# A change to a kernel

A Trainium2 kernel in raw Bass. Each change is traced through the code before it is run; then its result is given, and at the end why.

## The inputs

From the reference program:

~~~python
D_MODEL = 1024
BATCH = 1
SEQ = 2048
DEPTH = 1
DEC_BATCH = 1
DEC_SEQ = 32
PAST_LEN = 1024
CHUNK = 64
MIX_WIDTH = D_MODEL
MLSTM_WIDTH = MIX_WIDTH // 2
MLSTM_HEADS = 4
QK_DIM = MLSTM_WIDTH // MLSTM_HEADS
V_DIM = MLSTM_WIDTH // MLSTM_HEADS
ATT_WIDTH = MIX_WIDTH - MLSTM_WIDTH
ATT_HEADS = 8
ATT_HEAD_DIM = ATT_WIDTH // ATT_HEADS
KV_HEADS = 2
GQA_GROUP = ATT_HEADS // KV_HEADS
WINDOW = 128
WINDOW_CHUNKS = WINDOW // CHUNK
D_FF = 4 * D_MODEL
PLE_DIM = 256
EPS = 1e-6
PROJ_SIZES = (MLSTM_WIDTH, MLSTM_WIDTH, MLSTM_WIDTH, MLSTM_WIDTH, MLSTM_HEADS, MLSTM_HEADS,
              ATT_WIDTH, KV_HEADS * ATT_HEAD_DIM, KV_HEADS * ATT_HEAD_DIM)
PROJ_WIDTH = sum(PROJ_SIZES)
kernel_name = "hymba_mlstm_swa_sink_alibi_stream_step"
_drawn_inputs = setup_inputs
def setup_inputs(seed: int = 0) -> dict:
    key = jax.random.key(seed)
    ks = jax.random.split(key, 24)
    nrm = lambda k, shape, scale: jax.random.normal(k, shape, jnp.float32) * scale
    w_keep = min(WINDOW, PAST_LEN)
    return {
        "x_prompt": nrm(ks[0], (BATCH, SEQ, D_MODEL), 1.0),
        "x_sample": nrm(ks[1], (DEC_BATCH, DEC_SEQ, D_MODEL), 1.0),
        "cache_swa_k": nrm(ks[2], (DEPTH, DEC_BATCH, w_keep, KV_HEADS, ATT_HEAD_DIM), 1.0),
        "cache_swa_v": nrm(ks[3], (DEPTH, DEC_BATCH, w_keep, KV_HEADS, ATT_HEAD_DIM), 1.0),
        "state_mlstm_c": nrm(ks[4], (DEPTH, DEC_BATCH, MLSTM_HEADS, QK_DIM, V_DIM), 0.1),
        "state_mlstm_n": nrm(ks[5], (DEPTH, DEC_BATCH, MLSTM_HEADS, QK_DIM), 0.1),
        "state_mlstm_m": nrm(ks[6], (DEPTH, DEC_BATCH, MLSTM_HEADS), 1.0),
        "p_prompt": nrm(ks[7], (DEPTH, BATCH, SEQ, PLE_DIM), 1.0),
        "p_sample": nrm(ks[8], (DEPTH, DEC_BATCH, DEC_SEQ, PLE_DIM), 1.0),
        "g_mix": 1.0 + nrm(ks[9], (DEPTH, D_MODEL), 0.02),
        "w_in": nrm(ks[10], (DEPTH, D_MODEL, PROJ_WIDTH), D_MODEL ** -0.5),
        "b_igate": nrm(ks[11], (DEPTH, MLSTM_HEADS), 0.1),
        "b_fgate": 3.0 + nrm(ks[12], (DEPTH, MLSTM_HEADS), 0.1),
        "g_head": 1.0 + nrm(ks[13], (DEPTH, MLSTM_WIDTH), 0.02),
        "attn_sinks": nrm(ks[14], (DEPTH, ATT_HEADS), 0.5),
        "w_out": nrm(ks[15], (DEPTH, MIX_WIDTH, D_MODEL), MIX_WIDTH ** -0.5),
        "g_mlp": 1.0 + nrm(ks[16], (DEPTH, D_MODEL), 0.02),
        "w_up": nrm(ks[17], (DEPTH, D_MODEL, D_FF), D_MODEL ** -0.5),
        "w_down": nrm(ks[18], (DEPTH, D_FF, D_MODEL), D_FF ** -0.5),
        "g_ple": 1.0 + nrm(ks[19], (DEPTH, D_MODEL), 0.02),
        "w_ple_gate": nrm(ks[20], (DEPTH, D_MODEL, D_MODEL), D_MODEL ** -0.5),
        "w_ple_proj": nrm(ks[21], (DEPTH, PLE_DIM, D_MODEL), PLE_DIM ** -0.5),
        "g_final": 1.0 + nrm(ks[22], (D_MODEL,), 0.02),
    }
def setup_inputs(seed=0):
    import zlib
    import numpy as np
    out = dict(_drawn_inputs(seed))
    spreads = {}
    factors = {'g_head': 7.795, 'attn_sinks': 8.0, 'g_mlp': 3.424, 'g_ple': 8.0, 'g_final': 2.821}
    for name, (base, spread) in spreads.items():
        noise = np.random.default_rng([zlib.crc32(name.encode()), seed]).standard_normal(out[name].shape)
        drawn = base * np.exp(spread * noise) if base else spread * noise
        out[name] = __import__('jax').numpy.asarray(drawn.astype(out[name].dtype))
    for name, factor in factors.items():
        out[name] = (out[name] * factor).astype(out[name].dtype)
    return out
~~~

## The kernel

This version passes the check below. Parts that the changes do not touch are left out, as marked.

~~~python
from contextlib import ExitStack
from typing import NamedTuple
import concourse.bass as bass
from concourse import mybir
F32 = mybir.dt.float32
F32R = mybir.dt.float32r
ALU = mybir.AluOpType
ACT = mybir.ActivationFunctionType
AX = mybir.AxisListType
P = 128
D = 1024
KC = D // P
SEQ, DEC = 2048, 32
NT = SEQ // P
TOK = SEQ + DEC
HEADS, QK = 4, 128
# ... lines 17 to 19 left out
Q_COL = GATE_COL + 2 * HEADS
AH, KVH, HD = 8, 2, 64
GRP = AH // KVH
# ... lines 23 to 25 left out
FF = 4 * D
PLE = 256
EPS = 1e-6
MASKED = -1e30
MLP_BLOCK = 256
NB = 512
# ... lines 32 to 35 left out
def tile_at(i, slot):
    return Tile(i, slot, DEC if isinstance(i, int) and i == NT else P)
def reached(eng, sem, count):
    if isinstance(count, int) and count <= 0:
        return
    eng.wait_ge(sem, count)
def all_of(eng, sem, i, per=1):
    reached(eng, sem, (i + 1) * per)
def slot_loaded(eng, sems, t):
    reached(eng, sems[t.slot], t.i * 8 + 16 - 8 * t.slot)
def rounds(eng, body, last):
    for r in range(3):
        body(r, r % 2)
    with eng.Fori(0, (NT - 6) // 2) as turn:
        body(turn * 2 + 3, 1)
        body(turn * 2 + 4, 0)
    for r in range(NT - 3, last + 1):
        body(r, r % 2)
def exists(i):
    return not isinstance(i, int) or 0 <= i <= NT
def split_product(eng, out, lhs, rhs, chunks, first=True, last=True):
    (lh, ll), (rh, rl) = lhs, rhs
    for k in chunks:
        f, e = first and k == chunks[0], last and k == chunks[-1]
        eng.matmul(out, lh(k), rh(k), start=f, stop=False)
        eng.matmul(out, lh(k), rl(k), start=False, stop=False)
        ins = eng.matmul(out, ll(k), rh(k), start=False, stop=e)
    return ins
def token_rows(eng, i, n):
    return slice(i * P, i * P + n) if isinstance(i, int) else bass.ds(eng.snap(i * P), n)
def norm_rows(dve, sem, rooted, i, x, gain, out, stats, ms):
    base = i * NORM
    groups = 2 * D // NB
    for c in range(D // NB):
        ins = dve.bn_stats(stats[:, c, :], x[:, c * NB:(c + 1) * NB])
    ins.then_inc(sem, 1)
    by_group = stats.rearrange("p c (g s) -> p (c g) s", s=3)
    mean, spread = by_group[:, :, 1], by_group[:, :, 2]
    dve.wait_ge(sem, base + 1)
    dve.tensor_tensor(ms[:, 0:groups], mean, mean, ALU.mult).then_inc(sem, 1)
    dve.wait_ge(sem, base + 2)
    dve.scalar_tensor_tensor(ms[:, 0:groups], ms[:, 0:groups], float(D // groups), spread, ALU.mult, ALU.add).then_inc(sem, 1)
    dve.wait_ge(sem, base + 3)
    dve.reduce_sum(ms[:, 4:5], ms[:, 0:groups], AX.X).then_inc(sem, 1)
    dve.wait_ge(sem, base + 4)
    dve.tensor_scalar(ms[:, 5:6], ms[:, 4:5], 1.0 / D, EPS, ALU.mult, ALU.add).then_inc(sem, 1)
    all_of(dve, rooted, i)
    dve.scalar_tensor_tensor(out, x, ms[:, 6:7], gain, ALU.mult, ALU.mult).then_inc(sem, 1)
# ... lines 84 to 89 stand in the diff
    pool.wait_ge(made, 1)
    pool.affine_select(out=ident, in_=ident, compare_op=ALU.not_equal, fill=1.0, base=0,
                       pattern=[[-1, P]], channel_multiplier=1).then_inc(made, 1)
def mlstm_phase(nc, x_prompt, x_sample, g_mix, w_in, b_igate, b_fgate, g_head, state_c, state_n, state_m,
                mixed, out_c, out_n, out_m):
    MC = Q_COL
    PIECES = 4
    PC = MC // PIECES
    with ExitStack() as ctx:
        def sb(name, shape, dt=F32):
            return ctx.enter_context(nc.sbuf_tensor("m_" + name, shape, dt))
        def ps(name, shape):
            return ctx.enter_context(nc.psum_tensor("m_" + name, shape, F32))
        def sem(name):
            return ctx.enter_context(nc.semaphore("m_" + name))
        w_hi, w_lo = sb("w_hi", [P, KC, MC], F32R), sb("w_lo", [P, KC, MC], F32R)
        w_raw = sb("w_raw", [P, 2, PC])
        x = sb("x", [P, 2, D])
        hT_hi, hT_lo = sb("hT_hi", [P, 2, KC, P], F32R), sb("hT_lo", [P, 2, KC, P], F32R)
        gmix = sb("gmix", [P, D])
        q, k = sb("q", [P, 2, MW]), sb("k", [P, 2, MW])
# ... lines 111 to 117 left out
        ident = sb("ident", [P, P])
# ... lines 119 to 125 left out
        cols = sb("cols", [P, 16])
        stats, ms = sb("stats", [P, 2, 6]), sb("ms", [P, 8])
        minus_half = sb("minus_half", [P, HEADS])
# ... lines 129 to 139 left out
        ident_made, consts_in, const_sb, dec_in = sem("ident_made"), sem("consts_in"), sem("const_sb"), sem("dec_in")
        w_in_sem, w_hi_made, w_lo_made = [sem("w_raw0"), sem("w_raw1")], sem("w_hi_made"), sem("w_lo_made")
        x_in, normed, h_turned = [sem("x_in0"), sem("x_in1")], sem("normed"), sem("h_turned")
        h_hi, h_lo, rooted, heads_rooted = sem("h_hi"), sem("h_lo"), sem("rooted"), sem("heads_rooted")
        gates_ps, gates_sb, rows_ps, row_step, row_act = (sem(n) for n in ("gates_ps", "gates_sb", "rows_ps", "row_step", "row_act"))
        q_ps, k_ps, v_ps, o_ps = (sem(n) for n in ("q_ps", "k_ps", "v_ps", "o_ps"))
        q_sb, k_sb, v_sb, o_sb = (sem(n) for n in ("q_sb", "k_sb", "v_sb", "o_sb"))
        cols_ps, cols_sb, masked, decayed = (sem(n) for n in ("cols_ps", "cols_sb", "masked", "decayed"))
        qk_turned, qT_sb, kT_sb, q_scaled, k_scaled = (sem(n) for n in ("qk_turned", "qT_sb", "kT_sb", "q_scaled", "k_scaled"))
        qs_turned, qsT_sb, scores_ps, state_ps = (sem(n) for n in ("qs_turned", "qsT_sb", "scores_ps", "state_ps"))
        weighted, C_made, C_moved, num_ps, squared, fin_step, out_done, state_out = (
            sem(n) for n in ("weighted", "C_made", "C_moved", "num_ps", "squared", "fin_step", "out_done", "state_out"))
# ... lines 152 to 155 left out
        def _(sp):
            sp.dma_start(x[:, 0, :], x_prompt[0:P, :]).then_inc(x_in[0], 16)
            sp.dma_start(x[:, 1, :], x_prompt[P:2 * P, :]).then_inc(x_in[1], 16)
            sp.dma_start(gmix[:], g_mix.partition_broadcast(P)).then_inc(consts_in, 16)
            sp.dma_start(gbias[:, 0:1], b_igate.rearrange("(h a) -> h a", a=1)).then_inc(consts_in, 16)
            sp.dma_start(gbias[:, 1:2], b_fgate.rearrange("(h a) -> h a", a=1)).then_inc(consts_in, 16)
            sp.dma_start(ghead[:], g_head.partition_broadcast(P)).then_inc(consts_in, 16)
# ... lines 163 to 165 left out
            for n in range(PIECES * KC):
                c, col, raw = n // PIECES, n % PIECES * PC, n % 2
                reached(sp, w_lo_made, n - 1)
                sp.dma_start(w_raw[:, raw, :], w_in[c * P:(c + 1) * P, col:col + PC]).then_inc(w_in_sem[raw], 16)
            def body(r, slot):
                j = r - 1
                if exists(r + 2):
                    nxt = tile_at(r + 2, slot)
                    src = x_sample if nxt.n < P else x_prompt[token_rows(sp, nxt.i, P), :]
                    all_of(sp, h_turned, r)
                    sp.dma_start(x[0:nxt.n, nxt.slot, :], src).then_inc(x_in[nxt.slot], 16)
                if exists(j):
                    t = tile_at(j, 1 - slot)
                    dst = mixed[token_rows(sp, j, t.n), :]
                    all_of(sp, fin_step, j, FIN_STEPS)
                    sp.dma_start(dst, heads_out[0:t.n, :]).then_inc(out_done, 16)
                if isinstance(j, int) and j >= NT - 1:
                    which = j - (NT - 1)
                    all_of(sp, C_made, j)
                    all_of(sp, row_step, j, ROW_STEPS)
                    n = tile_at(j, 0).n
                    sp.dma_start(out_c[which].rearrange("h d v -> d h v"), C_new[:, :, 0:QK]).then_inc(state_out, 16)
                    sp.dma_start(out_n[which].rearrange("h d -> d h"), C_new[:, :, QK], allow_slow_non_contiguous=True).then_inc(state_out, 16)
                    sp.dma_start(out_m[which].rearrange("(h a) -> h a", a=1), m_rows[:, j % 2, n - 1:n]).then_inc(state_out, 16)
            rounds(sp, body, NT + 1)
            sp.wait_ge(out_done, 16 * (NT + 1))
            sp.wait_ge(state_out, 16 * 6)
        @block.gpsimd
        def _(pool):
# ... lines 195 to 199 left out
            pool.memset(minus_half[:], -0.5).then_inc(ident_made, 1)
            pool.wait_ge(ident_made, 5)
            def root(t):
                norm_root(pool, normed, rooted, t.i, ms[0:t.n], minus_half[0:t.n, 0:1])
            root(tile_at(0, 0))
            root(tile_at(1, 1))
            def body(r, slot):
                if exists(r + 2):
                    root(tile_at(r + 2, slot))
                if exists(r - 1):
                    m = tile_at(r - 1, 1 - slot).n
                    reached(pool, fin_step, (r - 1) * FIN_STEPS + 6)
                    pool.tensor_tensor(fin[0:m, 3, :], fin[0:m, 6, :], minus_half[0:m, :], ALU.pow).then_inc(heads_rooted, 1)
            rounds(pool, body, NT + 1)
        @block.scalar
        def _(act):
            def split_h(t):
                all_of(act, h_turned, t.i)
                all_of(act, o_ps, t.i - 2)
                act.activation(hT_hi[:, t.slot, :, 0:t.n], turned[:, :, 0:t.n], ACT.Copy).then_inc(h_hi, 1)
            split_h(tile_at(0, 0))
            for n in range(PIECES * KC):
                c, col, raw = n // PIECES, n % PIECES * PC, n % 2
                act.wait_ge(w_in_sem[raw], 16 * (n // 2 + 1))
                act.activation(w_hi[:, c, col:col + PC], w_raw[:, raw, :], ACT.Copy).then_inc(w_hi_made, 1)
# ... lines 225 to 370 left out
        def _(dve):
            def norm(t):
                slot_loaded(dve, x_in, t)
                xt = x[0:t.n, t.slot, :]
                norm_rows(dve, normed, rooted, t.i, xt, gmix[0:t.n, :], xt, stats[0:t.n], ms[0:t.n])
# ... lines 376 to 390 left out
            for n in range(PIECES * KC):
                c, col, raw = n // PIECES, n % PIECES * PC, n % 2
# ... lines 393 to 488 left out
def attention_phase(nc, x_prompt, x_sample, g_mix, w_in, sinks, w_out, cache_k, cache_v, mixed, x_mid,
                    out_k, out_v):
    QKV = AW + 2 * KVW
    PREV, CUR = 0, 1
    SCALE = HD ** -0.5
    with ExitStack() as ctx:
        def sb(name, shape, dt=F32):
            return ctx.enter_context(nc.sbuf_tensor("a_" + name, shape, dt))
        def ps(name, shape):
            return ctx.enter_context(nc.psum_tensor("a_" + name, shape, F32))
        def sem(name):
            return ctx.enter_context(nc.semaphore("a_" + name))
        def sems(names):
            return [sem(n) for n in names.split()]
        wa_hi, wa_lo = sb("wa_hi", [P, KC, QKV], F32R), sb("wa_lo", [P, KC, QKV], F32R)
        wo_hi, wo_lo = sb("wo_hi", [P, KC, D], F32R), sb("wo_lo", [P, KC, D], F32R)
        w_raw = sb("w_raw", [P, 2, D])
        x, x_sum = sb("x", [P, 2, D]), sb("x_sum", [P, 2, D])
        gmix = sb("gmix", [P, D])
        hT_hi, hT_lo = sb("hT_hi", [P, 2, KC, P], F32R), sb("hT_lo", [P, 2, KC, P], F32R)
# ... lines 509 to 522 left out
        ident = sb("ident", [P, P])
        stats, ms, minus_half = sb("stats", [P, 2, 6]), sb("ms", [P, 8]), sb("minus_half", [P, 1])
# ... lines 525 to 528 left out
        made, consts_in, const_sb, cache_turned, cache_out, last_out = sems("made consts_in const_sb cache_turned cache_out last_out")
        w_in_sem, (w_hi_made, w_lo_made) = sems("w_raw0 w_raw1"), sems("w_hi_made w_lo_made")
        x_in, heads_loaded, x_sum_in = sems("x_in0 x_in1"), sems("heads_in0 heads_in1"), sems("x_sum_in0 x_sum_in1")
        normed, rooted, h_turned, h_hi, h_lo = sems("normed rooted h_turned h_hi h_lo")
# ... lines 533 to 537 left out
        W_PIECES = 2 * KC
# ... lines 539 to 546 left out
        def _(sp):
# ... lines 548 to 553 left out
            for n in range(W_PIECES):
                c, raw = n % KC, n % 2
# ... lines 556 to 594 left out
            def root(t):
                norm_root(pool, normed, rooted, t.i, ms[0:t.n], minus_half[0:t.n])
            root(tile_at(0, 0))
            root(tile_at(1, 1))
            def body(r, slot):
                if exists(r + 2):
                    root(tile_at(r + 2, slot))
# ... lines 602 to 654 left out
        def _(pe):
            pe.wait_ge(made, 2)
            def turn(t, src, done):
                for c in range(KC):
                    ins = pe.transpose(turned[:, c, 0:t.n], src(c), ident[0:t.n, 0:t.n])
                ins.then_inc(done, 1)
# ... lines 661 to 667 left out
            def project_out(half, chunks):
                cols = slice(half * NB, (half + 1) * NB)
# ... lines 670 to 698 left out
            first, second = range(KC // 2), range(KC // 2, KC)
# ... lines 700 to 771 left out
        def _(dve):
            def norm(t):
                slot_loaded(dve, x_in, t)
                xt = x[0:t.n, t.slot, :]
                norm_rows(dve, normed, rooted, t.i, xt, gmix[0:t.n, :], xt, stats[0:t.n], ms[0:t.n])
            def split(i, hi_made, lo, hi, n, lo_made):
                all_of(dve, hi_made, i)
                dve.tensor_tensor(lo, turned[:, :, 0:n], hi, ALU.subtract).then_inc(lo_made, 1)
# ... lines 780 to 797 left out
            def divide(t, g):
# ... lines 799 to 807 left out
                dst = att[0:n, t.slot, g * GRP * HD:(g + 1) * GRP * HD].rearrange("p (h d) -> p h d", h=GRP)
                dve.tensor_tensor(dst, out_ps[g][0:n, 0:GRP * HD].rearrange("p (h d) -> p h d", h=GRP),
                                  f(DEN).unsqueeze(2).to_broadcast([n, GRP, HD]), ALU.mult).then_inc(averaged, 1)
            def add(t, half):
                cols = slice(half * NB, (half + 1) * NB)
# ... lines 813 to 830 left out
            for n in range(W_PIECES):
                c, raw = n % KC, n % 2
                hi, lo, width = (wa_hi, wa_lo, QKV) if n < KC else (wo_hi, wo_lo, D)
# ... lines 834 to 866 left out
def mlp_phase(nc, x_mid, g_mlp, w_up, w_down, x_mlp):
    BLOCKS = FF // MLP_BLOCK
    FC = MLP_BLOCK // P
    HALF = NT // 2
    GT = 4
    GW = GT * P
    TOKENS = HALF * P + DEC
    with ExitStack() as ctx:
        def sb(name, shape, dt=F32):
            return ctx.enter_context(nc.sbuf_tensor("f_" + name, shape, dt))
        def ps(name, shape):
            return ctx.enter_context(nc.psum_tensor("f_" + name, shape, F32))
        def sems(names):
            return [ctx.enter_context(nc.semaphore("f_" + n)) for n in names.split()]
        acc = sb("acc", [P, HALF + 1, D])
        h_even = sb("h", [P, D])
        hT_hi, hT_lo = sb("hT_hi", [P, KC, TOKENS], F32R), sb("hT_lo", [P, KC, TOKENS], F32R)
# ... lines 884 to 886 left out
        raw = sb("raw", [P, 2, D])
# ... lines 888 to 891 left out
        ident = sb("ident", [P, P])
        stats, ms, minus_half = sb("stats", [P, 2, 6]), sb("ms", [P, 8]), sb("minus_half", [P, 1])
        up_ps = [ps("up0", [P, FC, GW]), ps("up1", [P, FC, GW])]
        down_ps = [ps("down0", [P, D]), ps("down1", [P, D])]
        raw_in, (w_hi_made, w_lo_made) = sems("raw_in0 raw_in1"), sems("w_hi_made w_lo_made")
        made, gain_in, acc_out, cleared = sems("made gain_in acc_out cleared")
        acc_in = sems(" ".join(f"acc_in{n}" for n in range(HALF + 1)))
        normed, rooted, h_turned, h_hi, h_lo = sems("normed rooted h_turned h_hi h_lo")
        up_done, rectified, squared, u_hi, u_lo, down_done, added = sems("up_done rectified squared u_hi u_lo down_done added")
        PIECES = 8
# ... lines 902 to 915 left out
        def blocks(eng, half, body):
            first, last = half * BLOCKS, (half + 1) * BLOCKS - 1
# ... lines 918 to 924 left out
        def _(sp):
            def load_weights(first_col, b):
                up = w_up[:, first_col].rearrange("(n c p) f -> n p c f", n=2, p=P)
                down = w_down[first_col, :].rearrange("(n p) d -> n p d", p=P)
                for n in range(4):
                    dst = raw[:, n % 2, :]
# ... lines 931 to 941 left out
            for half in (0, 1):
                def body(b, slot, nxt):
                    if nxt is None:
                        return
                    if isinstance(nxt, int):
                        c = nxt % BLOCKS * MLP_BLOCK
                        load_weights(slice(c, c + MLP_BLOCK), nxt)
                    else:
                        load_weights(bass.ds((nxt - half * BLOCKS) * MLP_BLOCK, MLP_BLOCK), nxt)
                blocks(sp, half, body)
                for n, t in tiles(half):
                    reached(sp, added, down_count(half, (half + 1) * BLOCKS - 1, n))
                    sp.dma_start(x_mlp[token_rows(sp, t.i, t.n), :], acc[0:t.n, n, :]).then_inc(acc_out, 16)
# ... lines 955 to 959 left out
            sp.wait_ge(acc_out, 16 * (NT + 1))
        @block.gpsimd
        def _(pool):
            make_identity(pool, ident[:], made)
            pool.memset(minus_half[:], -0.5).then_inc(made, 1)
            pool.wait_ge(made, 3)
# ... lines 966 to 969 left out
        def _(act):
            def weights_hi(b, slot):
                for n in range(4):
                    reached(act, raw_in[n % 2], b * 32 + 16 * (n // 2 + 1))
                    act.activation(quarter(slot, n, up_hi, down_hi), raw[:, n % 2, :], ACT.Copy).then_inc(w_hi_made, 1)
            weights_hi(0, 0)
            for half in (0, 1):
                for n, t in tiles(half):
                    all_of(act, h_turned, t.i)
                    act.activation(hT_hi[:, :, n * P:n * P + t.n], up_ps[n % 2].rearrange("p c (a t) -> p (c a) t", t=P)[:, :, 0:t.n],
                                   ACT.Copy).then_inc(h_hi, 1)
                def body(b, slot, nxt):
                    for g, (n0, places, width) in enumerate(groups(half)):
                        count = up_count(half, b, g)
                        reached(act, up_done, count)
                        reached(act, u_lo, count - 1)
                        act.activation(u[:, :, 0:width], up_ps[g % 2][:, :, 0:width], ACT.Relu).then_inc(rectified, 1)
                        reached(act, squared, count)
                        reached(act, down_done, down_count(half, b - 1, n0 + places - 1))
                        dst = uT_hi[:, g] if g < 2 else us_hi[:, :, 0:DEC]
                        act.activation(dst, u[:, :, 0:width], ACT.Copy).then_inc(u_hi, 1)
                    if nxt is not None:
                        weights_hi(nxt, 1 - slot)
                blocks(act, half, body)
        @block.tensor
        def _(pe):
            pe.wait_ge(made, 2)
            pe.wait_ge(cleared, 1)
            for half in (0, 1):
                for n, t in tiles(half):
# ... lines 1000 to 1002 left out
                    dst = up_ps[n % 2].rearrange("p c (a t) -> p (c a) t", t=P)
                    for c in range(KC):
                        ins = pe.transpose(dst[:, c, 0:t.n], h[t.i % 2][0:t.n, c * P:(c + 1) * P], ident[0:t.n, 0:t.n])
                    ins.then_inc(h_turned, 1)
                all_of(pe, h_lo, tiles(half)[-1][1].i)
                def body(b, slot, nxt):
                    reached(pe, w_lo_made, b * PIECES + 4)
                    for g, (n0, places, width) in enumerate(groups(half)):
                        if g == 2:
                            reached(pe, rectified, up_count(half, b, 0))
                        cols = slice(n0 * P, n0 * P + width)
                        for f in range(FC):
                            fc = slice(f * P, (f + 1) * P)
                            ins = split_product(pe, up_ps[g % 2][:, f, 0:width],
                                                (lambda c: up_hi[:, slot, c, fc], lambda c: up_lo[:, slot, c, fc]),
                                                (lambda c: hT_hi[:, c, cols], lambda c: hT_lo[:, c, cols]), range(KC))
                        ins.then_inc(up_done, 1)
                    reached(pe, w_lo_made, b * PIECES + PIECES)
                    for g, (n0, places, width) in enumerate(groups(half)):
                        reached(pe, u_lo, up_count(half, b, g))
                        for n in range(n0, n0 + places):
                            if n >= 2:
                                reached(pe, added, down_count(half, b, n - 2))
                            else:
                                last = HALF - 2 if not half or n else HALF
                                reached(pe, added, down_count(half, b - 1, last if n == 0 else HALF - 1))
                            for c in range(D // NB):
                                cols = slice(c * NB, (c + 1) * NB)
# ... lines 1031 to 1035 left out
                                ins = split_product(pe, down_ps[n % 2][:, cols], lhs,
                                                    (lambda f: down_hi[:, slot, f, cols], lambda f: down_lo[:, slot, f, cols]), range(FC))
# ... lines 1038 to 1040 left out
        def _(dve):
            def weights_lo(b, slot, piece):
                n, cols = piece // 2, slice(piece % 2 * NB, (piece % 2 + 1) * NB)
                if piece % 2 == 0:
                    reached(dve, w_hi_made, b * 4 + n + 1)
                dve.tensor_tensor(quarter(slot, n, up_lo, down_lo)[:, cols], raw[:, n % 2, cols],
                                  quarter(slot, n, up_hi, down_hi)[:, cols], ALU.subtract).then_inc(w_lo_made, 1)
# ... lines 1048 to 1050 left out
            for half in (0, 1):
                def norm(n, t):
                    dve.wait_ge(acc_in[n], 16 * (half + 1) if n < HALF else 16)
                    all_of(dve, h_turned, t.i - 2)
                    norm_rows(dve, normed, rooted, t.i, acc[0:t.n, n, :], gmlp[0:t.n, :], h[t.i % 2][0:t.n, :], stats[0:t.n], ms[0:t.n])
                def split_h(n, t):
                    all_of(dve, h_hi, t.i)
                    dve.tensor_tensor(hT_lo[:, :, n * P:n * P + t.n], up_ps[n % 2].rearrange("p c (a t) -> p (c a) t", t=P)[:, :, 0:t.n],
                                      hT_hi[:, :, n * P:n * P + t.n], ALU.subtract).then_inc(h_lo, 1)
                for k, (n, t) in enumerate(tiles(half)):
                    norm(n, t)
# ... lines 1062 to 1064 left out
                        for piece in range(PIECES):
                            weights_lo(0, 0, piece)
                split_h(*tiles(half)[-1])
                def body(b, slot, nxt):
                    for g, (n0, places, width) in enumerate(groups(half)):
                        count = up_count(half, b, g)
                        part = u[:, :, 0:width]
                        reached(dve, rectified, count)
                        dve.tensor_tensor(part, part, part, ALU.mult).then_inc(squared, 1)
                        reached(dve, u_hi, count)
                        hi, lo = (uT_hi[:, g], uT_lo[:, g]) if g < 2 else (us_hi[:, :, 0:DEC], us_lo[:, :, 0:DEC])
                        dve.tensor_tensor(lo, part, hi, ALU.subtract).then_inc(u_lo, 1)
                    for n, t in tiles(half):
                        reached(dve, down_done, down_count(half, b, n))
                        first = isinstance(b, int) and b == half * BLOCKS
                        reached(dve, added, down_count(half, b - 1, n) if not first else 0)
                        if first:
                            all_of(dve, normed, t.i, NORM)
                        dve.tensor_tensor(acc[0:t.n, n, :], acc[0:t.n, n, :], down_ps[n % 2][0:t.n, :], ALU.add).then_inc(added, 1)
                        if nxt is not None and n < PIECES:
                            weights_lo(nxt, 1 - slot, n)
# ... lines 1086 to 1091 stand in the diff
        def ps(name, shape):
            return ctx.enter_context(nc.psum_tensor("e_" + name, shape, F32))
        def sems(names):
# ... lines 1095 to 1254 stand in the diff
    mixed = nc.dram_tensor("mixed_heads", [TOK, MW], F32, kind="Internal").ap()
    mlstm_phase(nc, x_prompt[0], x_sample[0], g_mix[0], w_in[0], b_igate[0], b_fgate[0], g_head[0],
                state_c[0, 0], state_n[0, 0], state_m[0, 0], mixed,
                (pc[0, 0], sc[0, 0]), (pn[0, 0], sn[0, 0]), (pm[0, 0], sm[0, 0]))
    flat = lambda a: a[0, 0].rearrange("w h d -> w (h d)")
    x_mid = nc.dram_tensor("x_after_mixers", [TOK, D], F32, kind="Internal").ap()
    attention_phase(nc, x_prompt[0], x_sample[0], g_mix[0], w_in[0], sinks[0], w_out[0], flat(cache_k), flat(cache_v),
                    mixed, x_mid, (flat(pk), flat(sk)), (flat(pv), flat(sv)))
    x_mlp = nc.dram_tensor("x_after_mlp", [TOK, D], F32, kind="Internal").ap()
    mlp_phase(nc, x_mid, g_mlp[0], w_up[0], w_down[0], x_mlp)
    ple_phase(nc, x_mlp, p_prompt[0, 0], p_sample[0, 0], g_ple[0], w_ple_gate[0], w_ple_proj[0], g_final, y_prompt[0], y_sample[0])
_INS = ["x_prompt", "x_sample", "cache_swa_k", "cache_swa_v", "state_mlstm_c", "state_mlstm_n", "state_mlstm_m",
        "p_prompt", "p_sample", "g_mix", "w_in", "b_igate", "b_fgate", "g_head", "attn_sinks", "w_out", "g_mlp",
        "w_up", "w_down", "g_ple", "w_ple_gate", "w_ple_proj", "g_final"]
_STATE = [(1, 1, HEADS, QK, QK), (1, 1, HEADS, QK), (1, 1, HEADS)]
_WINDOW = (1, 1, P, KVH, HD)
_OUTS = [(1, SEQ, D), (1, DEC, D), _WINDOW, _WINDOW, *_STATE, _WINDOW, _WINDOW, *_STATE]
def kernel(**inputs):
    import numpy as _np
    import concourse.bacc as _bacc
# ... lines 1275 to 1287 left out
~~~

## The check

Each version is built for the chip and then run in the instruction-level simulator with its race detector on. The run must end, and the outputs must be finite and agree with the reference within bounds. A version can fail by a data race, a semaphore race, a deadlock, NaN or inf, wrong values, a read of memory that it has not written, or a refusal by the build. The simulator fills memory that was never written with NaN and refuses most reads of bytes that still belong to an earlier tile. The race detector takes semaphore waits and drains, with what follows from them, as order. Queue order serves between TensorE's matmuls and transposes, except in the row-tile case below; on another engine it does not order a compute instruction's write after an earlier compute instruction's read, whatever the distance. It also counts as data races, when nothing orders them, two engines on one PSUM bank and 32-partition quadrant, reads included; two matmuls from different row tiles of one tiling mode into one bank and quadrant; and two Pool instructions in which different Q7 cores both read or both write the same 16 partitions, the cores being counted from each operand's start partition. A wait on an engine's compute instruction covers its earlier compute instructions. Most reads of SBUF or PSUM bytes last written under another tensor's name are refused, padding included.

## Change 1, to the kernel above

~~~diff
--- before.py
+++ after.py
@@ -84,6 +84,11 @@
 def norm_root(pool, sem, rooted, i, ms, minus_half):
     reached(pool, sem, i * NORM + 5)
     pool.tensor_tensor(ms[:, 6:7], ms[:, 5:6], minus_half, ALU.pow).then_inc(rooted, 1)
+def sums_root(pool, summed, rooted, i, ms, constants):
+    all_of(pool, summed, i)
+    pool.tensor_tensor(ms[:, 1:2], ms[:, 0:1], constants[:, 0:1], ALU.add).then_inc(rooted, 1)
+    reached(pool, rooted, i * 2 + 1)
+    pool.tensor_tensor(ms[:, 2:3], ms[:, 1:2], constants[:, 1:2], ALU.pow).then_inc(rooted, 1)
 NORM = 6
 def make_identity(pool, ident, made):
     pool.memset(ident, 0.0).then_inc(made, 1)
@@ -1086,6 +1091,8 @@
                 blocks(dve, half, body)
 def ple_phase(nc, x_mlp, p_prompt, p_sample, g_ple, w_gate, w_proj, g_final, y_prompt, y_sample):
     PC = PLE // P
+    W_PIECES = KC + PC
+    SLOTS = 4
     with ExitStack() as ctx:
         def sb(name, shape, dt=F32):
             return ctx.enter_context(nc.sbuf_tensor("e_" + name, shape, dt))
@@ -1095,160 +1102,198 @@
             return [ctx.enter_context(nc.semaphore("e_" + n)) for n in names.split()]
         wg_hi, wg_lo = sb("wg_hi", [P, KC, D], F32R), sb("wg_lo", [P, KC, D], F32R)
         wp_hi, wp_lo = sb("wp_hi", [P, PC, D], F32R), sb("wp_lo", [P, PC, D], F32R)
-        w_raw = sb("w_raw", [P, 2, D])
-        x, h, y, gate = sb("x", [P, 2, D]), sb("h", [P, 2, D]), sb("y", [P, 2, D]), sb("gate", [P, D])
-        p = sb("p", [P, 2, PLE])
+        w_raw = sb("w_raw", [P, W_PIECES, D])
+        x, p = sb("x", [P, SLOTS, D]), sb("p", [P, SLOTS, PLE])
+        h, y, gate = sb("h", [P, 2, D]), sb("y", [P, 2, D]), sb("gate", [P, D])
         gple, gfinal = sb("gple", [P, D]), sb("gfinal", [P, D])
         hT_hi, hT_lo = sb("hT_hi", [P, 2, KC, P], F32R), sb("hT_lo", [P, 2, KC, P], F32R)
         pT_hi, pT_lo = sb("pT_hi", [P, 2, PC, P], F32R), sb("pT_lo", [P, 2, PC, P], F32R)
         ident = sb("ident", [P, P])
-        stats, ms = sb("stats", [P, 2, 2, 6]), sb("ms", [P, 2, 8])
-        minus_half = sb("minus_half", [P, 1])
+        ms, ms_final = sb("ms", [P, 2, 3]), sb("ms_final", [P, 2, 3])
+        constants = sb("constants", [P, 2])
         turned, p_turned_ps = ps("turned", [P, KC, P]), ps("p_turned", [P, 4, P])
         gate_ps, ple_ps = ps("gate_ps", [P, D]), ps("ple_ps", [P, D])
-        made, gains_in, w_hi_made, w_lo_made, y_out = sems("made gains_in w_hi_made w_lo_made y_out")
-        w_in_sem, x_in, p_in = sems("w_raw0 w_raw1"), sems("x_in0 x_in1"), sems("p_in0 p_in1")
-        normed, rooted, finished, final_rooted = sems("normed rooted finished final_rooted")
+        made, gple_in, gfinal_in, w_hi_made, w_lo_made, y_out = sems("made gple_in gfinal_in w_hi_made w_lo_made y_out")
+        w_in_sem = sems("w_in0 w_in1 w_in2 w_in3 w_in4")
+        tile_in = sems("tile_in0 tile_in1 tile_in2 tile_in3")
+        summed, rooted, normed = sems("summed rooted normed")
+        final_summed, final_rooted, finished = sems("final_summed final_rooted finished")
         h_turned, h_hi, h_lo, p_turned, p_hi, p_lo = sems("h_turned h_hi h_lo p_turned p_hi p_lo")
         gate_done, ple_done, gated, mixed_in, x_new = sems("gate_done ple_done gated mixed_in x_new")
-        W_PIECES = KC + PC
+        def rounds_of_four(eng, body, last):
+            first, turns = 3, (NT - 6) // 4
+            for r in range(first):
+                body(r, r % SLOTS)
+            with eng.Fori(0, turns) as turn:
+                for k in range(SLOTS):
+                    body(turn * SLOTS + (first + k), (first + k) % SLOTS)
+            for r in range(first + turns * SLOTS, last + 1):
+                body(r, r % SLOTS)
+        def in_slot(eng, r, slot):
+            reached(eng, tile_in[slot], r * 8 + 8 * (4 - slot))
         block = ctx.enter_context(nc.Block())
         @block.sync
         def _(sp):
             def load(r, slot):
                 t = tile_at(r, slot)
-                src = x_mlp[token_rows(sp, r, t.n), :]
-                sp.dma_start(x[0:t.n, slot, :], src).then_inc(x_in[slot], 16)
+                sp.dma_start(x[0:t.n, slot, :], x_mlp[token_rows(sp, r, t.n), :]).then_inc(tile_in[slot], 16)
                 src = p_sample if t.n < P else p_prompt[token_rows(sp, r, P), :]
-                sp.dma_start(p[0:t.n, slot, :], src).then_inc(p_in[slot], 16)
+                sp.dma_start(p[0:t.n, slot, :], src).then_inc(tile_in[slot], 16)
             load(0, 0)
-            sp.dma_start(gple[:], g_ple.partition_broadcast(P)).then_inc(gains_in, 16)
-            sp.dma_start(gfinal[:], g_final.partition_broadcast(P)).then_inc(gains_in, 16)
-            load(1, 1)
-            for n in range(W_PIECES):
-                raw = n % 2
-                reached(sp, w_lo_made, n - 1)
-                src = w_gate[n * P:(n + 1) * P, :] if n < KC else w_proj[(n - KC) * P:(n - KC + 1) * P, :]
-                sp.dma_start(w_raw[:, raw, :], src).then_inc(w_in_sem[raw], 16)
-            def body(r, slot):
-                if exists(r - 1):
-                    t = tile_at(r - 1, 1 - slot)
-                    all_of(sp, finished, t.i, NORM)
+            sp.dma_start(gple[:], g_ple.partition_broadcast(P)).then_inc(gple_in, 16)
+            for n in range(0, W_PIECES, 2):
+                src = w_gate[n * P:(n + 2) * P, :] if n < KC else w_proj
+                sp.dma_start(w_raw[:, n:n + 2, :], src.rearrange("(c p) d -> p c d", p=P)).then_inc(w_in_sem[n // 2], 16)
+                if n == 2:
+                    load(1, 1)
+            sp.dma_start(gfinal[:], g_final.partition_broadcast(P)).then_inc(gfinal_in, 16)
+            def body(r, slot):
+                if exists(r - 2):
+                    t = tile_at(r - 2, slot % 2)
                     dst = y_sample if t.n < P else y_prompt[token_rows(sp, t.i, P), :]
+                    all_of(sp, finished, t.i)
                     sp.dma_start(dst, y[0:t.n, t.slot, :]).then_inc(y_out, 16)
-                if exists(r - 1) and exists(r + 1):
-                    load(r + 1, 1 - slot)
-            rounds(sp, body, NT + 1)
+                if exists(r + 2):
+                    load(r + 2, (slot + 2) % SLOTS)
+            rounds_of_four(sp, body, NT + 2)
             sp.wait_ge(y_out, 16 * (NT + 1))
         @block.gpsimd
         def _(pool):
             make_identity(pool, ident[:], made)
-            pool.memset(minus_half[:], -0.5).then_inc(made, 1)
-            pool.wait_ge(made, 3)
-            def root(t, sem, root_made, which):
-                norm_root(pool, sem, root_made, t.i, ms[0:t.n, which], minus_half[0:t.n])
-            root(tile_at(0, 0), normed, rooted, 0)
+            pool.memset(constants[:, 0:1], EPS).then_inc(made, 1)
+            pool.memset(constants[:, 1:2], -0.5).then_inc(made, 1)
+            pool.wait_ge(made, 4)
             def body(r, slot):
                 if exists(r + 1):
-                    root(tile_at(r + 1, 1 - slot), normed, rooted, 0)
-                if exists(r):
-                    root(tile_at(r, slot), finished, final_rooted, 1)
-            rounds(pool, body, NT)
+                    t = tile_at(r + 1, (slot + 1) % 2)
+                    sums_root(pool, summed, rooted, t.i, ms[0:t.n, t.slot], constants[0:t.n])
+                if exists(r - 1):
+                    t = tile_at(r - 1, (slot + 1) % 2)
+                    sums_root(pool, final_summed, final_rooted, t.i, ms_final[0:t.n, t.slot], constants[0:t.n])
+            body(-1, SLOTS - 1)
+            rounds_of_four(pool, body, NT + 1)
         @block.scalar
         def _(act):
-            def split(t):
-                all_of(act, h_turned, t.i)
-                all_of(act, gate_done, t.i - 2)
+            def sum_x(r, slot):
+                t = tile_at(r, slot % 2)
+                in_slot(act, r, slot)
+                all_of(act, h_turned, r - 2)
+                all_of(act, rooted, r - 2, 2)
+                act.activation(h[0:t.n, t.slot, :], x[0:t.n, slot, :], ACT.Square, scale=D ** -0.5,
+                               accum_out=ms[0:t.n, t.slot, 0:1]).then_inc(summed, 1)
+            def split(r, slot):
+                t = tile_at(r, slot % 2)
+                all_of(act, h_turned, r)
+                all_of(act, gate_done, r - 2)
                 act.activation(hT_hi[:, t.slot, :, 0:t.n], turned[:, :, 0:t.n], ACT.Copy).then_inc(h_hi, 1)
-                all_of(act, p_turned, t.i)
-                all_of(act, ple_done, t.i - 2)
+                all_of(act, p_turned, r)
+                all_of(act, ple_done, r - 2)
                 act.activation(pT_hi[:, t.slot, :, 0:t.n], p_turned_ps[:, 0:PC, 0:t.n], ACT.Copy).then_inc(p_hi, 1)
+            sum_x(0, 0)
             for n in range(W_PIECES):
-                raw = n % 2
-                act.wait_ge(w_in_sem[raw], 16 * (n // 2 + 1))
+                act.wait_ge(w_in_sem[n // 2], 16)
                 dst, c = (wg_hi, n) if n < KC else (wp_hi, n - KC)
-                act.activation(dst[:, c, :], w_raw[:, raw, :], ACT.Copy).then_inc(w_hi_made, 1)
-                if n == 1:
-                    split(tile_at(0, 0))
-            def body(r, slot):
+                act.activation(dst[:, c, :], w_raw[:, n, :], ACT.Copy).then_inc(w_hi_made, 1)
+                if n == 0:
+                    split(0, 0)
+            def body(r, slot):
+                before = tile_at(r - 1, (slot + 1) % 2)
+                m = before.n
+                if exists(r - 1):
+                    all_of(act, gate_done, r - 1)
+                    all_of(act, x_new, r - 2)
+                    act.activation(gate[0:m, :], gate_ps[0:m, :], ACT.Sigmoid).then_inc(gated, 1)
                 if exists(r + 1):
-                    split(tile_at(r + 1, 1 - slot))
-                t = tile_at(r, slot)
-                all_of(act, gate_done, r)
-                all_of(act, mixed_in, r - 1)
-                act.activation(gate[0:t.n, :], gate_ps[0:t.n, :], ACT.Sigmoid).then_inc(gated, 1)
-            rounds(act, body, NT)
+                    sum_x(r + 1, (slot + 1) % SLOTS)
+                if exists(r - 1):
+                    all_of(act, x_new, r - 1)
+                    all_of(act, final_rooted, r - 3, 2)
+                    reached(act, y_out, (r - 2) * 16)
+                    act.activation(y[0:m, before.slot, :], x[0:m, (slot + 3) % SLOTS, :], ACT.Square, scale=D ** -0.5,
+                                   accum_out=ms_final[0:m, before.slot, 0:1]).then_inc(final_summed, 1)
+                if exists(r + 1):
+                    split(r + 1, (slot + 1) % SLOTS)
+            rounds_of_four(act, body, NT + 1)
         @block.tensor
         def _(pe):
             pe.wait_ge(made, 2)
-            def turn(t):
-                all_of(pe, normed, t.i, NORM)
-                all_of(pe, h_lo, t.i - 1)
+            def turn(r, slot):
+                t = tile_at(r, slot % 2)
+                all_of(pe, normed, r)
+                all_of(pe, h_lo, r - 1)
                 for c in range(KC):
                     ins = pe.transpose(turned[:, c, 0:t.n], h[0:t.n, t.slot, c * P:(c + 1) * P], ident[0:t.n, 0:t.n])
                 ins.then_inc(h_turned, 1)
-                slot_loaded(pe, p_in, t)
-                all_of(pe, p_lo, t.i - 1)
+                in_slot(pe, r, slot)
+                all_of(pe, p_lo, r - 1)
                 for c in range(PC):
-                    ins = pe.transpose(p_turned_ps[:, c, 0:t.n], p[0:t.n, t.slot, c * P:(c + 1) * P], ident[0:t.n, 0:t.n])
+                    ins = pe.transpose(p_turned_ps[:, c, 0:t.n], p[0:t.n, slot, c * P:(c + 1) * P], ident[0:t.n, 0:t.n])
                 ins.then_inc(p_turned, 1)
-            turn(tile_at(0, 0))
-            pe.wait_ge(w_lo_made, W_PIECES)
-            def body(r, slot):
+            turn(0, 0)
+            def body(r, slot):
+                s = slot % 2
                 all_of(pe, h_lo, r)
-                all_of(pe, p_lo, r)
                 all_of(pe, gated, r - 1)
                 for c in range(D // NB):
                     cols = slice(c * NB, (c + 1) * NB)
-                    ins = split_product(pe, gate_ps[:, cols], (lambda k: hT_hi[:, slot, k, :], lambda k: hT_lo[:, slot, k, :]),
-                                        (lambda k: wg_hi[:, k, cols], lambda k: wg_lo[:, k, cols]), range(KC))
+                    for n in range(KC):
+                        if isinstance(r, int) and r == 0 and c == 0:
+                            pe.wait_ge(w_lo_made, n + 1)
+                        ins = split_product(pe, gate_ps[:, cols], (lambda k: hT_hi[:, s, k, :], lambda k: hT_lo[:, s, k, :]),
+                                            (lambda k: wg_hi[:, k, cols], lambda k: wg_lo[:, k, cols]), [n], n == 0, n == KC - 1)
                     if c == 0 and exists(r + 1):
-                        turn(tile_at(r + 1, 1 - slot))
+                        turn(r + 1, (slot + 1) % SLOTS)
                 ins.then_inc(gate_done, 1)
+                all_of(pe, p_lo, r)
                 all_of(pe, mixed_in, r - 1)
+                if isinstance(r, int) and r == 0:
+                    pe.wait_ge(w_lo_made, W_PIECES)
                 for c in range(D // NB):
                     cols = slice(c * NB, (c + 1) * NB)
-                    ins = split_product(pe, ple_ps[:, cols], (lambda k: pT_hi[:, slot, k, :], lambda k: pT_lo[:, slot, k, :]),
+                    ins = split_product(pe, ple_ps[:, cols], (lambda k: pT_hi[:, s, k, :], lambda k: pT_lo[:, s, k, :]),
                                         (lambda k: wp_hi[:, k, cols], lambda k: wp_lo[:, k, cols]), range(PC))
                 ins.then_inc(ple_done, 1)
-            rounds(pe, body, NT)
+            rounds_of_four(pe, body, NT)
         @block.vector
         def _(dve):
-            def norm(t):
-                slot_loaded(dve, x_in, t)
-                all_of(dve, h_turned, t.i - 2)
-                norm_rows(dve, normed, rooted, t.i, x[0:t.n, t.slot, :], gple[0:t.n, :], h[0:t.n, t.slot, :], stats[0:t.n, 0], ms[0:t.n, 0])
-            def split(t):
-                all_of(dve, h_hi, t.i)
+            def norm(r, slot):
+                t = tile_at(r, slot % 2)
+                all_of(dve, rooted, r, 2)
+                dve.scalar_tensor_tensor(h[0:t.n, t.slot, :], x[0:t.n, slot, :], ms[0:t.n, t.slot, 2:3],
+                                         gple[0:t.n, :], ALU.mult, ALU.mult).then_inc(normed, 1)
+            def split(r, slot):
+                t = tile_at(r, slot % 2)
+                all_of(dve, h_hi, r)
                 dve.tensor_tensor(hT_lo[:, t.slot, :, 0:t.n], turned[:, :, 0:t.n], hT_hi[:, t.slot, :, 0:t.n], ALU.subtract).then_inc(h_lo, 1)
-                all_of(dve, p_hi, t.i)
+                all_of(dve, p_hi, r)
                 dve.tensor_tensor(pT_lo[:, t.slot, :, 0:t.n], p_turned_ps[:, 0:PC, 0:t.n], pT_hi[:, t.slot, :, 0:t.n], ALU.subtract).then_inc(p_lo, 1)
-            dve.wait_ge(gains_in, 32)
-            norm(tile_at(0, 0))
+            dve.wait_ge(gple_in, 16)
+            norm(0, 0)
             for n in range(W_PIECES):
-                raw = n % 2
                 hi, lo, c = (wg_hi, wg_lo, n) if n < KC else (wp_hi, wp_lo, n - KC)
                 dve.wait_ge(w_hi_made, n + 1)
-                dve.tensor_tensor(lo[:, c, :], w_raw[:, raw, :], hi[:, c, :], ALU.subtract).then_inc(w_lo_made, 1)
-                if n == 1:
-                    split(tile_at(0, 0))
-            norm(tile_at(1, 1))
-            def body(r, slot):
+                dve.tensor_tensor(lo[:, c, :], w_raw[:, n, :], hi[:, c, :], ALU.subtract).then_inc(w_lo_made, 1)
+                if n == 0:
+                    split(0, 0)
+            dve.wait_ge(gfinal_in, 16)
+            def body(r, slot):
+                before = tile_at(r - 1, (slot + 1) % 2)
+                m, s = before.n, before.slot
+                xb = x[0:m, (slot + 3) % SLOTS, :]
+                if exists(r - 1):
+                    all_of(dve, ple_done, r - 1)
+                    all_of(dve, gated, r - 1)
+                    dve.tensor_tensor(gate[0:m, :], gate[0:m, :], ple_ps[0:m, :], ALU.mult).then_inc(mixed_in, 1)
+                    all_of(dve, mixed_in, r - 1)
+                    dve.tensor_tensor(xb, xb, gate[0:m, :], ALU.add).then_inc(x_new, 1)
                 if exists(r + 1):
-                    split(tile_at(r + 1, 1 - slot))
-                t = tile_at(r, slot)
-                n = t.n
-                all_of(dve, ple_done, r)
-                all_of(dve, gated, r)
-                dve.tensor_tensor(h[0:n, slot, :], gate[0:n, :], ple_ps[0:n, :], ALU.mult).then_inc(mixed_in, 1)
-                all_of(dve, mixed_in, r)
-                dve.tensor_tensor(x[0:n, slot, :], x[0:n, slot, :], h[0:n, slot, :], ALU.add).then_inc(x_new, 1)
-                all_of(dve, x_new, r)
-                reached(dve, y_out, (r - 1) * 16)
-                norm_rows(dve, finished, final_rooted, r, x[0:n, slot, :], gfinal[0:n, :], y[0:n, slot, :], stats[0:n, 1], ms[0:n, 1])
-                if exists(r + 2):
-                    norm(tile_at(r + 2, slot))
-            rounds(dve, body, NT)
+                    norm(r + 1, (slot + 1) % SLOTS)
+                if exists(r - 1):
+                    all_of(dve, final_rooted, r - 1, 2)
+                    dve.scalar_tensor_tensor(y[0:m, s, :], xb, ms_final[0:m, s, 2:3], gfinal[0:m, :], ALU.mult, ALU.mult).then_inc(finished, 1)
+                if exists(r + 1):
+                    split(r + 1, (slot + 1) % SLOTS)
+            rounds_of_four(dve, body, NT + 1)
 def build(nc, x_prompt, x_sample, cache_k, cache_v, state_c, state_n, state_m, p_prompt, p_sample,
           g_mix, w_in, b_igate, b_fgate, g_head, sinks, w_out, g_mlp, w_up, w_down, g_ple,
           w_ple_gate, w_ple_proj, g_final, y_prompt, y_sample, pk, pv, pc, pn, pm, sk, sv, sc, sn, sm):
~~~

### Trace

1. Hunks in order.
   - `sums_root` is new: two Pool ops on columns 0 to 2 of `ms`, raising `rooted` by two a tile.
   - The `ple_phase` buffers change: `w_raw` has ten pieces, `x` and `p` four slots, `ms` and `ms_final` `[P,2,3]`, and `constants` two columns. `stats` and `minus_half` go.
   - The semaphores change: `tile_in0..3`, `w_in0..4`, `summed`, `final_summed`, and split gain semaphores.
   - `rounds_of_four` and `in_slot` are new.
   - SP loads two tiles ahead and stores two behind.
   - Pool takes one extra call, `body(-1, 3)`.
   - ACT gains the two Square sums, into `h` and `y`.
   - PE waits for the weights piece by piece in round 0.
   - DVE loses `norm_rows`, multiplies in place in `gate`, and lags one tile.

2. Does `rounds_of_four` cover each round once? `turns = (16-6)//4 = 2`. The prologue takes r = 0, 1, 2. The loop takes 3 to 6 and 7 to 10 with slots 3, 0, 1, 2. The tail starts at 11. Slot is r mod 4 throughout and `slot % 2` is the parity of r. Every symbolic r is 3 to 10, so r-3 through r+2 all exist, and tile 16 (32 rows) is met only with integer r. Closed.

3. SBUF per partition: `wg` 65536, `wp` 16384, `w_raw` 40960, `x` 16384, `p` 4096, `h`, `y` and `gate` 20480, gains 8192, `hT` 16384, `pT` 4096, `ident` 512, small ones 56. The sum is 193080 bytes. The Trainium skill's SBUF page leaves about 208 KiB, or 212992. It fits. PSUM stays 2+1+2+2 = 7 banks.

4. Load counts. Each tile adds 32 to `tile_in[slot]`. `r * 8 + 8 * (4 - slot)` gives 32 for r = 0, 1, 2 and 3, 64 for r = 4 (32+32) and r = 5 (40+24), and 160 for r = 16, the fifth tile of slot 0. Could a partial x load plus a partial p load meet the wait? No, 32 is the full sum of both. Could tile 4's increments meet tile 0's wait? Its load follows `all_of(sp, finished, 0)` in body 2, after both waiters have passed.

5. Does that load overwrite live data? Body r loads r+2 into slot (r-2) mod 4 after finished(r-2). The DVE instruction behind finished is the last reader of x. It waited on `final_rooted`, which follows `final_summed`, so the ACT Square is done. DVE also waited `ple_done`, which follows PE's transpose of `p`. All readers are covered.

6. Weights. `w_raw[:, n:n+2, :]` receives rows n·128 to (n+2)·128 as `"(c p) d -> p c d"`, partition first on the SBUF side. n = 8 takes all 256 rows of `w_proj`. Five semaphores serve n//2 = 0 to 4 at 16 each. No piece is overwritten, so the dropped `w_lo_made` wait on SP is not needed. DVE reads a piece after `w_hi_made`, which follows ACT's wait on its DMA.

7. Pool. `made` reaches 2 at the identity and 4 after both constants, and Pool waits 4. `body(-1, 3)` handles tile 0, slot 0. Body 0 handles tile 1; body 1 handles tile 2 and final tile 0; body 17 handles final tile 16. `reached(pool, rooted, i * 2 + 1)` orders the pow after the add. All operands start at partition 0, so each core keeps its own partitions, and all lie in SBUF. DVE's `all_of(dve, rooted, r, 2)` wants 2(r+1), which is the pow. The scale 1/32 inside Square gives x²/1024, so the sum is the mean; adding EPS and raising to -0.5 restores the earlier formula.

8. Reuse of `ms` and `h`. `sum_x(r)` waits h_turned(r-2) and rooted 2(r-1). The first shows PE has finished reading `h` and, through `normed`, that DVE has read column 2 of tile r-2. The second shows Pool has read column 0. Pool's write of column 2 follows summed(r), so it inherits both. DVE's write to `h` follows ACT's scratch write through rooted(r).

9. Reuse of `ms_final` and `y`. For tile j = r-1, ACT waits `final_rooted` at 2(r-2), which covers tile j-2, and `x_new` for tile j. DVE raised that `x_new` after its finished(j-2) instruction, so the old column 2 is read. For `y`, r = 3 writes tile 2 into slot 0 and waits `y_out` at 16, tile 0's store; r = 17 waits 240, stores 0 to 14.

10. Can store r-2 help meet `y_out >= (r-2)*16` while store r-3 is in flight? SP issues store r-2 on finished(r-2) without waiting for `y_out`. The Trainium skill's DMA page says DMAs from one queue do not complete in FIFO order and that increments in flight together can fill a count, so on silicon this is a real exposure. Before the change, DVE waited `(r - 1) * 16` in round r while store r-1 could be out beside store r-2: the same overlap of two stores with the same unordered counts, and that version passed the check. The change moves the waiter from DVE to ACT and adds no third store, since store r-1 needs finished(r-1), which comes after this Square. It stays a residual risk, not a new fault.

11. `gate` and x. ACT writes `gate` for r-1 after x_new(r-2), when DVE's add has read it. DVE multiplies after `gated` and `ple_done`, and adds after `mixed_in`. Is DVE's in-place write of x ordered after its own earlier read in `norm(r-1)`? Queue order alone would not serve; but `ple_done` comes from PE, which waited `normed` for r-1, so the wait covers it. ACT's earlier read of x is behind `rooted`.

12. PSUM. `turned` for r+1 is written after h_lo(r), by which time both ACT and DVE have read. `p_turned_ps` follows p_lo(r). The later `all_of(pe, p_lo, r)` still precedes the ple matmuls. `gate_ps` is rewritten after gated(r-1) and `ple_ps` after mixed_in(r-1). `hT` and `pT` slots are rewritten after gate_done and ple_done of r-2; those PE instructions waited on `h_lo` and `p_lo`, so DVE's reads of the high parts are done. No cross-engine bank overlap remains.

13. Accumulation groups. `[n], n == 0, n == KC - 1` starts at the first chunk and stops at the eighth, as one call did. `turn(r+1)` sits between the two column halves in other banks. In round 0 the waits n+1 = 1 to 8 precede their chunks, and `W_PIECES` = 10 precedes `wp`.

14. Deadlock at the start: ACT sums tile 0, Pool roots it, DVE norms it, PE turns it, ACT splits after piece 0, DVE splits after piece 0, and the remaining pieces flow with no wait on PE. PE's `turn(1)` waits `normed` 2, given by DVE body 0 after the pieces and `gfinal_in`; ACT body 0 gives `summed` 2 before its split waits on PE. No cycle.

15. Middle trip, r = 5. ACT gates tile 4 from PE body 4, sums tile 6 (loaded by SP body 4 after finished(2), DVE body 3), then waits x_new(4), which DVE gives before norm(6). Pool roots 6, then final 4. DVE norms 6, then finishes 4. PE turns 6 after normed(6). ACT and DVE split 6 last. Each wait points backward.

16. End, r = 17: ACT and DVE handle tile 16 with 32 rows, parity 0, x slot (1+3)%4 = 0. SP body 18 stores `y_sample`, and `y_out` reaches 272 = 16·17. Stale columns 32 to 127 of `hT` for tile 16 are written tile 14 data, and only rows 0 to 31 are read out.

17. Weighing. No certain fault was found. The riskiest new access is ACT's scratch Square into `y`, closed by `reached(act, y_out, (r - 2) * 16)` to the extent step 10 allows; next is the scratch write to `h`, closed by `all_of(act, h_turned, r - 2)`. The remaining doubt is `accum_out` handling and register use in the four-body loop. The forecast is a pass.

Verdict before the run: it passes the check (chance of passing: 85 in 100).

### Result

The version failed with a semaphore race.

~~~text
SemaphoreRace: Activation (I-11026) waits for semaphore $227 e_y_out >= 224, which can be met by SP (I-10574) (incremented it to 224) and also by SP (I-10576) (incremented it to 240): on hardware the wait may pass after either.
~~~

## Trying a fix

Step 10 found this and wrongly excused it: in ACT round 16, 224 counts stores 0 to 13, while SP's store 14 supplies 240. Each store must wait for its predecessor's increment; one SP wait does that for every round, 17 included, without another semaphore.

~~~diff
--- before.py
+++ after.py
@@ -1153,4 +1153,5 @@
                     dst = y_sample if t.n < P else y_prompt[token_rows(sp, t.i, P), :]
                     all_of(sp, finished, t.i)
+                    reached(sp, y_out, t.i * 16)
                     sp.dma_start(dst, y[0:t.n, t.slot, :]).then_inc(y_out, 16)
                 if exists(r + 2):
~~~

Before store j, SP waits for 16j, exactly stores 0 to j-1, so store 14 follows the increment to 224 and store 15 the one to 240. Tile 0 skips the wait; the final 272 stays. SP waits only for its own issued stores, so no cycle appears. No space or semaphore is added. The remaining risks are the extra loop expression and a fault that this message hid. Chance of passing: 88 in 100.

The patched version passed the check.

The run confirms that the added wait removes the race; the patched version was not run on a chip. The line cures the fault, and covers the wait at 240 too, by giving up the overlap of two stores; SP also holds `load(r + 2, ...)` back behind that wait. "Each store must wait for its predecessor's increment" is too strong: it is enough that store 14 cannot help to fill the count of 224, nor store 15 that of 240. One semaphore per slot of `y` would do that too.

## Why change 1 failed

The Trainium skill's DMA page says that two DMAs in flight on one semaphore can fill a count early; on a chip, store 13 might then send squares to `y_prompt` (not run). Before the change, DVE's `norm` of tile r had already waited for a load that SP issued after store r-2, and store r-1, which needs `finished` of tile r-1, came after that wait. In the failing version `sum_x(r + 1, ...)` gives similar cover until no tile 17 exists (inferred from the silent rounds).

The trace in hindsight. Step 10 went wrong. It found the fault and then discharged it with "the same overlap of two stores with the same unordered counts, and that version passed the check". What made the old version pass was not looked for: the load behind `slot_loaded(dve, x_in, t)`, which served up to r = 16.

The new SP body issues store r-2 and then `load(r + 2, ...)` only if that tile exists, so no load follows store 13. Running round 16 by hand against ACT's `if exists(r + 1)` would have shown the cover gone. Step 16 checked rows, slots and the total 272, but not which increments could meet the late waits. Step 9 counted 240 at r = 17 without asking this either, and that wait has the same gap (not reported). Step 17's "No certain fault was found" rests on step 10.

To carry over. When a change moves a wait on a semaphore that several DMAs raise, or the loads and stores around it, show for each increment the wait does not count that it is ordered after the wait or after the increments it counts, or show that the waiting engine had already waited for something that covers the counted ones, as with the load in `sum_x(r + 1, ...)`. Rerun the last rounds too, where a load that carried that order may no longer exist.
